# A change to a kernel

A Trainium2 kernel in raw Bass. Each change is traced through the code before it is run; then its result is given, and at the end why.

## The inputs

From the reference program:

~~~python
D_MODEL = 1024
BATCH = 1
SEQ = 256
DEPTH = 1
MLA_HEADS = 8
Q_LORA_RANK = 256
KV_LORA_RANK = 128
QK_NOPE_DIM = 64
QK_ROPE_DIM = 32
V_HEAD_DIM = 64
MLA_SCALE = (QK_NOPE_DIM + QK_ROPE_DIM) ** -0.5
Q_BLOCK = 128
RET_HEADS = 8
RET_HEAD_DIM = 64
RET_CHUNK = 128
D_MIX = MLA_HEADS * V_HEAD_DIM + RET_HEADS * RET_HEAD_DIM
D_FF = 2816
ROPE_THETA = 10000.0
EPS = 1e-6
IN_SIZES = (Q_LORA_RANK, KV_LORA_RANK, QK_ROPE_DIM,
            RET_HEADS * RET_HEAD_DIM, RET_HEADS * RET_HEAD_DIM,
            RET_HEADS * RET_HEAD_DIM, RET_HEADS * RET_HEAD_DIM)
D_IN = sum(IN_SIZES)
SPLIT_POINTS = tuple(int(s) for s in np.cumsum(IN_SIZES)[:-1])
DA_HEADS = 4
DA_HEAD_DIM = 64
DA_V_DIM = 2 * DA_HEAD_DIM
DA_QK_WIDTH = DA_HEADS * 2 * DA_HEAD_DIM
DA_WIDTH = DA_HEADS * DA_V_DIM
HB_HEADS = 4
HB_HEAD_DIM = 64
HB_WIDTH = HB_HEADS * HB_HEAD_DIM
MAX_NEG_LOGIT = 80.0
GC_HEADS = 4
GC_KEY_DIM = 32
GC_VAL_DIM = 64
GC_KEY_WIDTH = GC_HEADS * GC_KEY_DIM
GC_GATE_RANK = 16
def setup_inputs(seed=0):
    out = dict(first_inputs(seed))
    for name, value in second_inputs(seed + 1).items():
        if name != "x":
            out[name + "_2"] = value
    return out
def setup_inputs(seed=0):
    import zlib
    import numpy as np
    out = dict(_drawn_inputs(seed))
    spreads = {}
    factors = {'ffn1_norm': 5.267,
     'mix_norm': 3.255,
     'q_norm': 8.0,
     'kv_norm': 8.0,
     'ffn2_norm': 7.475,
     'final_norm': 2.731,
     'norm_mix_g_2': 3.759,
     'diff_subln_g_2': 51.918,
     'hgrn_norm_g_2': 8.0,
     'gla_gate_w2_2': 3.125,
     'gla_gate_b_2': 8.0,
     'gla_norm_g_2': 8.0,
     'norm_mlp_g_2': 8.0}
    for name, (base, spread) in spreads.items():
        noise = np.random.default_rng([zlib.crc32(name.encode()), seed]).standard_normal(out[name].shape)
        drawn = base * np.exp(spread * noise) if base else spread * noise
        out[name] = __import__('jax').numpy.asarray(drawn.astype(out[name].dtype))
    for name, factor in factors.items():
        out[name] = (out[name] * factor).astype(out[name].dtype)
    return out
~~~

## The kernel

This version passes the check below. Parts that the changes do not touch are left out, as marked.

~~~python
from contextlib import ExitStack
import numpy as np
import concourse.bass as bass
from concourse import mybir
F32 = mybir.dt.float32
F32R = mybir.dt.float32r
I32 = mybir.dt.int32
U8 = mybir.dt.uint8
ALU = mybir.AluOpType
ACT = mybir.ActivationFunctionType
AX = mybir.AxisListType
P = 128
S = 256
M = S // P
D = 1024
KD = D // P
# ... lines 17 to 25 left out
H = 8
# ... lines 27 to 30 left out
HD = 64
# ... lines 32 to 36 left out
DH = 4
NMOD = 6
LR = 16
LAM_INIT = 0.8 - 0.6 * float(np.exp(-0.3 * 0))
# ... lines 41 to 44 left out
U_UKV = U_UQ + 1
U_O = U_UKV + 1
U_F2 = U_O + 4
U_IN2 = U_F2 + U_FFN
U_LR = U_IN2 + 8
U_ATT = U_LR + 1
U_GATES = U_ATT + 6
U_UP = U_GATES + 12
U_OUT = U_UP + 4
# ... lines 54 to 65 stand in the diff
HEAD_ORDER = (0, 1, 2, 3, 4, 5, 6, 7)
def head_place(hh):
    if hh < DH:
        return (0, 2, 1, 3)[hh], 0, hh // 2, 64 * (hh % 2), 64
    return hh - DH, 1, 2, 32 * (hh - DH), 32
def build(nc, a, out):
    with ExitStack() as ctx:
# ... lines 73 to 77 left out
        def sb(name, shape, dt=F32):
            t = at(name, shape, dt, top[0])
            top[0] += (size(shape, dt) + 31) // 32 * 32
            return t
# ... lines 82 to 85 left out
        xT_hi = sb("xT_hi", [P, KD, S], F32R)
        xT_lo = sb("xT_lo", [P, KD, S], F32R)
# ... lines 88 to 99 left out
        akT = at("akT", [P, DH, S], F32, norm_row_at)
# ... lines 101 to 104 left out
        rows = sb("rows", [NROW, P])
        cols = sb("cols", [P, NROW])
# ... lines 107 to 110 left out
        lgd = sb("lgd", [P, 2, H])
        lgt = sb("lgt", [P, 2, H])
# ... lines 113 to 115 left out
        lb1 = sb("lb1", [P, 2, 2])
        lbt = sb("lbt", [P, 2, 2])
        lamp = sb("lamp", [P, 4, 64])
# ... lines 119 to 125 stand in the diff
        ss = sb("ss", [P, 2, 2, M])
        tot = sb("tot", [P, 2, M])
        rms = sb("rms", [P, M])
# ... lines 129 to 136 left out
        rowsum = sb("rowsum", [P, M, H])
        rinv = sb("rinv", [P, M, H])
        gsum = sb("gsum", [P, M, H])
        gvar = sb("gvar", [P, M, H])
        grms = sb("grms", [P, M, H])
        grstd = sb("grstd", [P, M, H])
# ... lines 143 to 157 left out
        kT = place("kT", [QK, H, S], 0)
        qf = place("qf", [P, M, H * QK], 8)
        mix_a = place("mix_a", [P, M, 512], 8)
        kf = place("kf", [P, M, H * QK], 14)
        v1 = place("v1", [P, M, H * VD], 20)
        rv = place("rv", [P, M, H * HD], 24)
        sgr = place("sgr", [P, M, H * HD], 28)
        mix_r = place("mix_r", [P, M, 512], 32)
        rqkT = place("rqkT", [P, 2, 4, S], 36)
        qT = place("qT", [QK, H, S], 36)
# ... lines 168 to 184 left out
        aqT = place("aqT", [P, DH, S], 83)
# ... lines 186 to 203 left out
        merged = place("merged", [P, M, D], 24)
# ... lines 205 to 211 left out
        def sig(name):
            if name not in named:
                named[name] = ctx.enter_context(nc.semaphore(name))
            return named[name]
# ... lines 216 to 219 left out
        def width(c):
            return {U_IN + 6: 4 * C0, U_IN + 7: 4 * C0, U_UQ: 2 * H * QK, U_UKV: D, U_LR: KD * P}.get(c, UC)
# ... lines 222 to 229 left out
        w_uq, w_ukv, w_o = blocks_of(a["w_uq"]), blocks_of(a["w_ukv"]), blocks_of(a["w_o"])
        w_ups = [blocks_of(a["w_up_a_2"]), blocks_of(a["w_up_b_2"]), blocks_of(a["w_up_c_2"])]
        w_out, w_1, w_2 = blocks_of(a["w_out_2"]), blocks_of(a["mlp_w1_2"]), blocks_of(a["mlp_w2_2"])
# ... lines 233 to 235 left out
        def _(sp):
            def load(c, pieces, i=0):
                if c >= RAW or not isinstance(i, int):
                    sp.wait_ge(lo_ready, c + 4 * i - RAW + 1)
                for dst, src in pieces:
                    sp.dma_start(dst, src).then_inc(landed[c % RAW], 16)
# ... lines 242 to 244 left out
            def kind_b(c, w, k0, n=D):
                s = slot(raw, c, 2, n)
                return [(s[:, j, :], w[:, k0 + j, 0:n]) for j in (0, 1)]
# ... lines 248 to 252 left out
            def ffn(f, u0):
                def chunk_loads(i, with_ada):
                    for w, c in ((w_gate[f], u0), (w_up[f], u0 + 2)):
                        for half in range(2):
                            k0 = 4 * half if with_ada else K_HALVES[f][half]
                            load(c + half, kind_a(c + half, w, k0, 512 * i), i)
# ... lines 259 to 265 left out
                for half in range(2):
                    c = u0 + 4 * NFULL + half
                    s = slot(raw, c, 4, 512)
                    load(c, [(s[:, :, 256 * n:256 * n + 256], w[f][:, 4 * half:4 * half + 4, 512 * NFULL:FF])
                             for n, w in enumerate((w_gate, w_up))])
                for d in range(KF // 2):
                    c = u0 + 4 * NFULL + 2 + d
                    load(c, kind_b(c, w_down[f], 2 * d))
# ... lines 274 to 280 left out
            sp.dma_start(pos_i[R_POS:R_POS + M, :], a["positions"].rearrange("b (m p) -> (b m) p", p=P))\
                .then_inc(sig("pos_in"), 16)
            sp.dma_start(x[:, :, :], a["x"].rearrange("b (m p) d -> p (b m) d", p=P)).then_inc(sig("x_in"), 16)
            def spread(dst, src, done="spread_in"):
                sp.dma_start(dst, src.partition_broadcast(P)).then_inc(sig(done), 16)
# ... lines 286 to 291 left out
            def spreads():
                spread(inv[:, :], a["inv_freq"][0, :])
                spread(lgd[:, 0, :], a["ret_decay_fwd"][0, :])
                spread(lgd[:, 1, :], a["ret_decay_bwd"][0, :])
# ... lines 296 to 302 stand in the diff
            spread(gt_row[:, 1, :], a["ada_b_2"][0, 5 * D:6 * D], "gains_in")
            for j, (n, col) in enumerate([(512, C0), (512, C0 + 512), (512, C0 + 1024), (C0, 0), (512, C0 + 1536)]):
                for half in range(2):
                    c = U_IN + 2 * j + half
                    load(c, kind_a(c, w_in, K_HALVES[1][half], col, n))
            load(U_UQ, kind_b(U_UQ, w_uq, 0, H * QK))
# ... lines 309 to 315 stand in the diff
                    c = U_IN2 + 2 * j + half if j < 4 else U_ATT + 2 * (j - 4) + half
                    load(c, kind_a(c, w_in2, 4 * half, 512 * ((j + 3) % 7)))
                if j == 3:
                    s = slot(raw, U_LR, KD, P)
                    load(U_LR, [(s[:, k:k + 4, :], w_in2[:, k:k + 4, C_LR:C_LR + P]) for k in (0, 4)])
            for j in range(6):
                for half in range(2):
                    c = U_GATES + 2 * j + half
                    load(c, kind_a(c, w_in2, 4 * half, C_LR + 2 * LR + 512 * j))
# ... lines 325 to 331 stand in the diff
                for job in range(2):
                    for half in range(2):
                        c = U_W1 + 2 * job + half
                        load(c, kind_a(c, w_1, 4 * half, 1024 * i + 512 * job), i)
            for d in range(KF2 // 2):
                load(U_W2 + d, kind_b(U_W2 + d, w_2, 2 * d))
# ... lines 338 to 341 left out
        def _(pe):
# ... lines 343 to 346 left out
            def unit_a(c, pair, k0, first, last, n=512, i=0):
                pe.wait_ge(lo_ready, c + 4 * i + 1)
                hi, lo = slot(w_hi, c, 4, n), slot(w_lo, c, 4, n)
                for m in range(M):
                    for j in range(4):
                        k = k0 + j
                        mm = three(pj[:, 2 * pair + m, 0:n], xT_hi[:, k, m * P:(m + 1) * P],
                                   xT_lo[:, k, m * P:(m + 1) * P], hi[:, j, :], lo[:, j, :],
                                   first and j == 0, last and j == 3)
                mm.then_inc(unit_done, 1)
            def job(c, pair, n=512, halves=K_HALVES[0], t=None):
                if t is not None:
                    pe.wait_ge(sig("xT_lo"), KD * t + 4)
                unit_a(c, pair, halves[0], True, False, n)
                if t is not None:
                    pe.wait_ge(sig("xT_lo"), KD * t + KD)
                unit_a(c + 1, pair, halves[1], False, True, n)
            def unit_b(c, hi_T, lo_T, k0, first, last, free=None, nk=2, n=512):
                pe.wait_ge(lo_ready, c + 1)
                hi, lo = slot(w_hi, c, nk, 2 * n), slot(w_lo, c, nk, 2 * n)
                for h in (1, 0):
                    if free:
                        free(h)
                    for m in range(M):
                        for j in range(nk):
                            k = k0 + j
                            mm = three(pj[:, 2 * h + m, 0:n], hi_T[:, k, m * P:(m + 1) * P],
                                       lo_T[:, k, m * P:(m + 1) * P], hi[:, j, h * n:(h + 1) * n],
                                       lo[:, j, h * n:(h + 1) * n], first and j == 0, last and j == nk - 1)
                    if h == 1 and last:
                        mm.then_inc(sig("half1"), 1)
                mm.then_inc(unit_done, 1)
            def turn(src, banks=range(4)):
                for b in banks:
                    for kk_ in range(2):
                        for m in range(M):
                            mm = pe.transpose(aux[:, b, kk_ * S + m * P:kk_ * S + (m + 1) * P],
                                              src(2 * b + kk_, m), ident[:, :])
                    mm.then_inc(sig("turned"), 1)
            def ffn(f, u0, t_x):
# ... lines 387 to 394 left out
                def chunk_of(i, first):
# ... lines 396 to 398 left out
                    else:
                        pe.wait_ge(sig("xT_lo"), KD * t_x + 4)
# ... lines 401 to 403 left out
                    else:
                        pe.wait_ge(sig("xT_lo"), KD * t_x + KD)
# ... lines 406 to 447 left out
            pe.transpose(pj[:, 0, 0:NROW], rows[:, :], ident[0:NROW, 0:NROW]).then_inc(sig("cols_turned"), 1)
# ... lines 449 to 475 left out
            def ret_values(h):
# ... lines 477 to 479 left out
                for m in range(M):
                    for jt in range(M):
                        mm = pe.matmul(aux[:, 2 + m, h * HD:(h + 1) * HD], rpT[:, h % 2, jt, m * P:(m + 1) * P],
                                       rv[:, jt, h * HD:(h + 1) * HD], start=(jt == 0), stop=(jt == 1))
                mm.then_inc(sig("ret_valued"), 1)
            def ret_step(s):
                if s < H:
# ... lines 487 to 514 left out
            unit_b(U_UQ, cT_hi, cT_lo, 0, True, True, r_g_read, n=384)
# ... lines 516 to 520 left out
            unit_b(U_UKV, cT_hi, cT_lo, 2, True, True, nk=1)
# ... lines 522 to 535 left out
            pe.wait_ge(sig("rpT_ready"), H)
# ... lines 537 to 564 left out
            for s in range(H + 2):
                if s < H:
                    mla_scores(s)
                if 1 <= s <= H:
# ... lines 569 to 576 stand in the diff
            pe.wait_ge(sig("x_ready"), 3)
            turn(lambda k, m: x[:, m, k * P:(k + 1) * P], (2, 3))
            pe.wait_ge(sig("x_ready"), 4)
            turn(lambda k, m: x[:, m, k * P:(k + 1) * P], (0, 1))
            ffn(1, U_F2, 3)
            pe.wait_ge(sig("xn_ready"), 1)
            turn(lambda k, m: xn[:, m, k * P:(k + 1) * P])
# ... lines 584 to 601 left out
            for k in range(KD):
                mm = three(aux[:, 0, 0:S], hi[:, k, :], lo[:, k, :], xT_hi[:, k, :], xT_lo[:, k, :],
                           k == 0, k == KD - 1)
            mm.then_inc(unit_done, 1)
            c = U_ATT
# ... lines 607 to 665 left out
            def rec_values():
                pe.wait_ge(sig("far_ready"), 1)
                for hh in HEAD_ORDER:
                    bank, kind, g, r, kd = head_place(hh)
                    for m in range(M):
                        col = kind * S + m * P
                        dst = aux[:, 2 + m, hh * HD:(hh + 1) * HD]
                        pe.matmul(dst, near[:, bank, col:col + P], v2[:, m, hh * HD:(hh + 1) * HD],
                                  start=True, stop=False)
                        mm = pe.matmul(dst, far[:, bank, col:col + P], v2[:, 1 - m, hh * HD:(hh + 1) * HD],
                                       start=False, stop=True)
                mm.then_inc(sig("rec_valued"), 1)
            def gate_unit(s):
# ... lines 679 to 685 left out
                unit_a(U_GATES + s, (j + 1) % 2, 4 * (s % 2), s % 2 == 0, s % 2 == 1)
# ... lines 687 to 700 left out
            assert 12 - LEVELS == DH - 1
            pe.wait_ge(sig("omix_ready"), 1)
            pe.wait_ge(sig("biased"), DH)
            turn(lambda k, m: omix_r[:, m, k * P:(k + 1) * P], (0, 1))
            pe.wait_ge(sig("gates_raw"), 6)
            def branch_free(n):
                def free(h):
                    if n:
                        pe.wait_ge(sig("branch_read"), 2 * n - 1 if h else 2 * n)
                return free
            pe.wait_ge(sig("xT_lo"), 5 * KD + 2)
            unit_b(U_UP, xT_hi, xT_lo, 0, True, True)
            diff_turn(DH - 1)
            diff_values(DH - 2)
            diff_values(DH - 1)
            pe.wait_ge(sig("xT_lo"), 5 * KD + 4)
            unit_b(U_UP + 1, xT_hi, xT_lo, 2, True, True, branch_free(1))
            pe.wait_ge(sig("omix_ready"), 2)
            turn(lambda k, m: omix_a[:, m, (k - 4) * P:(k - 3) * P], (2, 3))
            pe.wait_ge(sig("xT_lo"), 5 * KD + 6)
# ... lines 721 to 731 stand in the diff
                pe.wait_ge(sig("sq_ready"), n + 2 * i)
                for j in range(4):
                    for m in range(M):
# ... lines 735 to 737 left out
            def mlp_jobs(i, first):
                for par in range(2):
                    c = U_W1 + 2 * par
                    prev = not (first and par == 0)
                    if not prev:
                        pe.wait_ge(sig("xT_lo"), 7 * KD + 4)
                    unit_a(c, par, 0, True, False, i=i)
                    if not prev:
                        pe.wait_ge(sig("xT_lo"), 8 * KD)
# ... lines 747 to 752 left out
            for d in range(KF2 // 2):
# ... lines 754 to 759 left out
                unit_b(U_W2 + d, hT_hi, hT_lo, 2 * d, d == 0, d == KF2 // 2 - 1,
                       (lambda h: pe.wait_ge(sig("sq_ready"), KF2 // 4)) if d == 0 else None)
        @block.scalar
        def _(act):
            steps = [0]
            def step(ins):
                steps[0] += 1
                ins.then_inc(sig("act_step"), 1)
            def settle():
                act.wait_ge(sig("act_step"), steps[0])
            def split(c, i=0):
                act.wait_ge(landed[c % RAW], 32 * (c // RAW + 1) + 32 * i)
                if c >= SPLIT or not isinstance(i, int):
                    act.wait_ge(unit_done, c + 4 * i - SPLIT + 1)
                n = width(c)
                act.activation(w_hi[:, c % SPLIT, 0:n], raw[:, c % RAW, 0:n], ACT.Copy).then_inc(hi_ready, 1)
            def operand(t, gain=None, bias=None, order=(0, 1, 2, 3), start=0):
                for n, b in enumerate(order, start):
                    act.wait_ge(sig("turned"), 4 * t + n + 1)
                    for k in (2 * b, 2 * b + 1):
                        src, dst = aux[:, b, (k % 2) * S:(k % 2 + 1) * S], xT_hi[:, k, :]
                        if bias is not None:
                            ins = act.activation(dst, src, ACT.Identity, bias=bias[:, k:k + 1], scale=gain[:, k:k + 1])
                        elif gain is not None:
                            ins = act.activation(dst, src, ACT.Copy, scale=gain[:, k:k + 1])
                        else:
                            ins = act.activation(dst, src, ACT.Copy)
                        ins.then_inc(sig("xT_hi"), 1)
# ... lines 788 to 792 left out
            def root(n, src, dst=rms):
                act.wait_ge(sig("ss_ready"), n + 1)
                act.activation(dst[:, :], src, ACT.Sqrt, bias=eps[:, 0:1], scale=1.0 / D)\
# ... lines 796 to 802 left out
            def load_sqrt():
                act.activation(root_of_one[:, :], one[:, :], ACT.Sqrt)
# ... lines 805 to 811 left out
            def ffn(f, u0, t_stats, between=None):
                n = (NFULL + 1) * f
                def silu(i, cols=512):
                    for m in range(M):
                        ins = act.activation(chunk[:, 0, m, 0:cols], pj[:, m, 0:cols], ACT.Silu,
                                             scale=rstd[:, m:m + 1])
# ... lines 818 to 854 left out
            act.activation(cond[:, :], cols[:, R_C:R_C + KD], ACT.Silu).then_inc(sig("cond_ready"), 1)
# ... lines 856 to 862 left out
            def logs():
# ... lines 864 to 868 left out
                act.activation(lgt[:, :, :], lgt[:, :, :], ACT.Ln, bias=one[:, 0:1]).then_inc(sig("logs_out"), 1)
            ffn(0, U_F1, 0, (sines, logs))
            split(U_IN)
            operand(1, cols[:, R_MIX:R_MIX + KD], order=(2, 3, 0, 1))
# ... lines 873 to 886 left out
            for m in range(M):
                ins = act.activation(rv[:, m, :], pj[:, m, :], ACT.Copy, scale=rstd[:, m:m + 1])
# ... lines 889 to 894 left out
            for m in range(M):
                ins = act.activation(p0[:, m, :], pj[:, 2 + m, 0:C0], ACT.Copy, scale=rstd[:, m:m + 1])
# ... lines 897 to 903 left out
            step(act.activation(crms[:, :, 0], cs[:, :, 0], ACT.Sqrt, bias=eps[:, 0:1], scale=1.0 / QR))
            act.activation(crms[:, :, 1], cs[:, :, 1], ACT.Sqrt, bias=eps[:, 0:1], scale=1.0 / KVR)\
# ... lines 906 to 909 left out
            for k in range(3):
                act.activation(cT_hi[:, k, :], pj[:, 2 + k // 2, (k % 2) * S:(k % 2 + 1) * S], ACT.Copy,
                               scale=cols[:, R_Q + k:R_Q + k + 1]).then_inc(sig("cT_hi"), 1)
# ... lines 913 to 916 left out
            for m in range(M):
                ins = act.activation(sgr[:, m, :], pj[:, m, :], ACT.Silu, scale=rstd[:, m:m + 1])
# ... lines 919 to 923 left out
            for m in range(M):
                ins = act.activation(qf[:, m, :].rearrange("p (h n) -> p h n", h=2), pj[:, m:4:2, 0:384], ACT.Copy,
                                    scale=crstd[:, m, 0:1])
# ... lines 927 to 929 left out
            split(U_O)
            act.wait_ge(unit_done, U_O)
            for m in range(M):
# ... lines 933 to 935 left out
                ins = act.activation(kdst, src[:, :, :, 0:NOPE], ACT.Copy, scale=crstd[:, m, 1:2])
                ins = act.activation(vdst, src[:, :, :, NOPE:P], ACT.Copy, scale=crstd[:, m, 1:2])
            ins.then_inc(sig("kv_ready"), 1)
            split(U_O + 1)
# ... lines 940 to 944 left out
            act.activation(tmp_r[:, :, :, :].rearrange("p a m s -> p (a m s)"),
                           mix_r[:, :, :].rearrange("p m n -> p (m n)"), ACT.Square).then_inc(sig("gn_square"), 1)
            act.wait_ge(sig("gvar_ready"), 1)
            act.activation(grms[:, :, :], gvar[:, :, :], ACT.Sqrt, bias=eps[:, 0:1], scale=1.0 / HD)\
                .then_inc(sig("grms_ready"), 1)
            for h in range(H):
                act.wait_ge(sig("mla_max"), h + 1)
                if h >= 2:
                    act.wait_ge(sig("prob_turned"), h - 1)
                for m in range(M):
# ... lines 955 to 961 stand in the diff
            operand(3, cols[:, R_G2:R_G2 + KD], order=(2, 3, 0, 1))
            ffn(1, U_F2, 2)
# ... lines 964 to 980 left out
            act.activation(rms2[:, :, :], ms[:, :, :], ACT.Sqrt).then_inc(sig("rms_ready"), 1)
            operand(4, scale_m[:, :], modc[:, 0, :])
# ... lines 983 to 985 left out
            def softplus(g):
                act.wait_ge(sig("abs_z"), 1 if g.start == 0 else 2)
                step(act.activation(ee[:, :, g, :], ee[:, :, g, :], ACT.Exp, scale=-1.0))
                settle()
                act.activation(ee[:, :, g, :], ee[:, :, g, :], ACT.Ln, bias=one[:, 0:1])\
# ... lines 991 to 1011 left out
            split(U_ATT)
# ... lines 1013 to 1020 left out
            act.activation(ee[:, :, 0:2, :], ee[:, :, 0:2, :], ACT.Ln, bias=one[:, 0:1]).then_inc(sig("lb_log"), 1)
            split(U_ATT + 1)
            act.activation(lrT[:, :], aux[0:2 * LR, 0, 0:S], ACT.Copy).then_inc(sig("lrT_ready"), 1)
            split(U_ATT + 2)
            act.wait_ge(sig("gla_z"), 1)
            for d in range(2):
                ins = act.activation(zz[:, d, 2, :], aux[:, 1, d * S:(d + 1) * S], ACT.Identity,
                                    bias=cols[:, R_GB + d:R_GB + d + 1])
            ins.then_inc(sig("gla_z_read"), 1)
            def diff_exp(h):
                act.wait_ge(sig("diff_max"), h + 1)
                for j in range(2):
                    for m in range(M):
                        ins = act.activation(dmap[:, j, m, :], dmap[:, j, m, :], ACT.Exp, bias=dl[:, j, m:m + 1],
# ... lines 1035 to 1066 left out
            split(U_ATT + 3)
# ... lines 1068 to 1070 left out
            split(U_ATT + 4)
            split(U_ATT + 5)
            stage(chunk[:, 1, :, :], 1, 0, 512).then_inc(sig("staged"), 1)
            for lvl in range(1, LEVELS):
                level_exps(lvl)
                split(U_GATES + lvl - 1)
# ... lines 1077 to 1080 left out
            split(U_GATES + 8)
# ... lines 1082 to 1085 left out
            split(U_GATES + 9)
            gates_copy(3)
            split(U_GATES + 10)
            diff_exp(0)
            act.wait_ge(sig("rec_valued"), 1)
# ... lines 1091 to 1120 stand in the diff
            diff_out(3)
            act.wait_ge(sig("oa_copied"), DH)
            act.activation(sq_a[:, :, :], omix_a[:, :, :], ACT.Square).then_inc(sig("head_square"), 1)
# ... lines 1124 to 1135 stand in the diff
            split(U_W1)
            stats_by_half(4, 7)
            operand(7, scale_f[:, :], modc[:, 3, :])
# ... lines 1139 to 1171 left out
        def _(dve):
            steps = [0]
            def step(ins):
                steps[0] += 1
                ins.then_inc(sig("dve_step"), 1)
            def settle():
                dve.wait_ge(sig("dve_step"), steps[0])
            def split(c, i=0):
                dve.wait_ge(hi_ready, c + 4 * i + 1)
                n = width(c)
                dve.tensor_tensor(w_lo[:, c % SPLIT, 0:n], raw[:, c % RAW, 0:n],
                                  w_hi[:, c % SPLIT, 0:n].bitcast(F32), ALU.subtract).then_inc(lo_ready, 1)
            def operand(t, gain=None, bias=None, order=(0, 1, 2, 3), start=0):
                n = 2 * start
                for b in order:
                    for k in (2 * b, 2 * b + 1):
                        n += 1
                        src = aux[:, b, (k % 2) * S:(k % 2 + 1) * S]
                        hi, dst = xT_hi[:, k, :].bitcast(F32), xT_lo[:, k, :]
                        dve.wait_ge(sig("xT_hi"), KD * t + (n + 1) // 2 * 2)
                        if bias is not None:
                            if n > 2:
                                dve.wait_ge(sig("xT_lo"), KD * t + n - 2)
                            step(dve.tensor_scalar(biased[:, k % 2, :], src, gain[:, k:k + 1], bias[:, k:k + 1],
                                                   ALU.mult, ALU.add))
                            settle()
                            ins = dve.tensor_tensor(dst, biased[:, k % 2, :], hi, ALU.subtract)
                        else:
                            if gain is not None:
                                ins = dve.scalar_tensor_tensor(dst, src, gain[:, k:k + 1], hi, ALU.mult, ALU.subtract)
                            else:
                                ins = dve.tensor_tensor(dst, src, hi, ALU.subtract)
                        ins.then_inc(sig("xT_lo"), 1)
# ... lines 1205 to 1221 left out
            def modulation():
                dve.wait_ge(sig("mod_sum"), 1)
                for g in (0, 3):
                    ins = dve.tensor_tensor(modc[:, g:g + 2, :].rearrange("p g k -> p (g k)"),
                                            aux[:, 2, KD * g:KD * (g + 2)],
                                            cols[:, R_ADAB + KD * g:R_ADAB + KD * (g + 2)], ALU.add)
                step(ins)
                settle()
                for dst, g, r in ((scale_m, 1, R_GM2), (scale_f, 4, R_GF2)):
                    dve.scalar_tensor_tensor(dst[:, :], modc[:, g, :], 1.0, cols[:, r:r + KD], ALU.add, ALU.mult)
# ... lines 1232 to 1236 left out
            def ffn(f, u0, t_stats, between=None):
                n = (NFULL + 1) * f
                def product(i, cols=512, c0=0, pair=1):
                    dve.wait_ge(sig("silu_done"), n + i)
                    for m in range(M):
                        ins = dve.scalar_tensor_tensor(chunk[:, 1, m, 0:cols], pj[:, 2 * pair + m, c0:c0 + cols],
                                                       rstd[:, m:m + 1], chunk[:, 0, m, 0:cols], ALU.mult, ALU.mult)
# ... lines 1244 to 1294 left out
            dve.tensor_copy(rows[R_POS:R_POS + M, :], pos_i[R_POS:R_POS + M, :]).then_inc(sig("pos_row"), 1)
            dve.wait_ge(sig("cols_turned"), 1)
            dve.tensor_copy(cols[:, :], pj[:, 0, 0:NROW]).then_inc(sig("cols_ready"), 1)
            operand(0, cols[:, R_G1:R_G1 + KD])
            split(U_F1)
            def make_angles():
                dve.wait_ge(sig("spread_in"), 16 * 7)
                for m in range(M):
                    for a_ in range(2):
                        ins = dve.tensor_scalar(ang[:, a_, m, :], inv[:, :], cols[:, R_POS + m:R_POS + m + 1], None, ALU.mult)
                step(ins)
                settle()
                step(dve.tensor_scalar(turns[:, 0, :, :], ang[:, 0, :, :], 1 / TURN, None, ALU.mult))
# ... lines 1308 to 1321 left out
            def logs():
                dve.scalar_tensor_tensor(lgt[:, :, :], lgd[:, :, :], -1.0, lgd[:, :, :], ALU.mult, ALU.max)
                step(dve.tensor_tensor(lamt[:, :, :], lamp[:, 0:4:2, :], lamp[:, 1:4:2, :], ALU.mult))
                lb_cols = cols[:, R_LB:R_LB + 4].rearrange("p (d g) -> p d g", d=2)
                dve.tensor_tensor(lbt[:, :, :], lb_cols, lb_cols, ALU.subtract)
                settle()
                dve.tensor_reduce(lams[:, 0:2], lamt[:, :, :], AX.X, ALU.add).then_inc(sig("logs_in"), 1)
            def masks_and_bounds():
                dve.wait_ge(sig("ramps"), 1)
# ... lines 1331 to 1337 stand in the diff
                    dve.tensor_scalar(masks[:, lvl, :], idx_x[:, :], float(2 ** lvl), None, ALU.is_ge)
                dve.wait_ge(sig("logs_out"), 1)
                step(dve.scalar_tensor_tensor(lgd[:, :, :], lgd[:, :, :], 0.0, lgt[:, :, :], ALU.min, ALU.subtract))
                dve.scalar_tensor_tensor(lams[:, 2:3], lams[:, 1:2], -LAM_INIT, lams[:, 0:1], ALU.add, ALU.subtract)
# ... lines 1342 to 1352 left out
            operand(1, cols[:, R_MIX:R_MIX + KD], order=(2, 3, 0, 1))
# ... lines 1354 to 1371 left out
            def rotate_ret(n):
                src = pj[:, 2 * n:2 * n + 2, :]
                s4 = src.rearrange("p m (h n) -> p m h n", n=HD)
                o4 = rqk[:, n, :, :].rearrange("p m (h n) -> p m h n", n=HD)
                def heads(t):
                    return t.unsqueeze(2).to_broadcast([P, M, H, 32])
# ... lines 1378 to 1386 left out
            def decayed(h):
# ... lines 1388 to 1391 left out
                for jt in range(M):
                    ins_ = dve.scalar_tensor_tensor(rpT[:, h % 2, jt, :], aux[:, h % 2, jt * S:(jt + 1) * S],
                                                    HD ** -0.5, decay[:, h % 2, P * (1 - jt):P * (1 - jt) + S],
                                                    ALU.mult, ALU.mult)
                ins_.then_inc(sig("rpT_ready"), 1)
                if h + 2 < H:
                    dve.wait_ge(sig("rpT_ready"), h + 1)
                    decay_log(h + 2)
            def heads64(t):
                return t.unsqueeze(3).to_broadcast([P, M, H, HD])
            r4 = aux[:, 2:4, :].rearrange("p m (h n) -> p m h n", n=HD)
            mr4 = mix_r[:, :, :].rearrange("p m (h n) -> p m h n", n=HD)
            def centre():
                dve.wait_ge(sig("ret_valued"), H)
                dve.wait_ge(sig("q_rot"), 1)
                step(dve.tensor_reduce(gsum[:, :, :], r4, AX.X, ALU.add))
                settle()
                step(dve.tensor_scalar(gsum[:, :, :], gsum[:, :, :], -1.0 / HD, None, ALU.mult))
                settle()
                dve.tensor_tensor(mr4, r4, heads64(gsum[:, :, :]), ALU.add).then_inc(sig("centred"), 1)
# ... lines 1412 to 1432 left out
            step(rotate(k1, k2, k1, k2, trig[:, 0, :, 32:48], trig[:, 1, :, 32:48], mix_r[:, :, 0:16],
                        mix_r[:, :, 256:272]))
# ... lines 1435 to 1439 left out
            for k in range(3):
                dve.wait_ge(sig("cT_hi"), max(k + 1, 2))
                dve.scalar_tensor_tensor(cT_lo[:, k, :], pj[:, 2 + k // 2, (k % 2) * S:(k % 2 + 1) * S],
                                         cols[:, R_Q + k:R_Q + k + 1], cT_hi[:, k, :].bitcast(F32),
# ... lines 1444 to 1454 left out
            def mla_heads(t):
                return t.unsqueeze(2).to_broadcast([P, M, H, 16])
            def mla_temp(k):
                return mix_r[:, :, 256 * k:256 * k + 128].rearrange("p m (h n) -> p m h n", n=16)
# ... lines 1459 to 1462 left out
            split(U_O)
            split(U_O + 1)
            dve.wait_ge(sig("kv_ready"), 1)
            dve.tensor_copy(kf[:, :, :].rearrange("p m (h n) -> p m h n", n=QK)[:, :, :, NOPE:QK],
                            p0[:, :, QR + KVR:C0].unsqueeze(2).to_broadcast([P, M, H, ROPE]))\
# ... lines 1468 to 1473 left out
            dve.tensor_reduce(gvar[:, :, :].rearrange("p m h -> p (m h)"),
                              tmp_r[:, :, :, :].rearrange("p a m s -> p (a m s)").rearrange("p (x n) -> p x n", n=HD),
# ... lines 1476 to 1486 left out
            for s in range(H + 1):
                if s < H:
# ... lines 1489 to 1491 left out
                if s == 1:
                    dve.wait_ge(sig("grms_ready"), 1)
                    dve.wait_ge(sig("centred"), 1)
                    step(dve.reciprocal(grstd[:, :, :], grms[:, :, :]))
                    settle()
                    step(dve.tensor_tensor(mr4, mr4, heads64(grstd[:, :, :]), ALU.mult))
# ... lines 1498 to 1510 stand in the diff
            residual(4, U_O + 3, 1.0)
            operand(3, cols[:, R_G2:R_G2 + KD], order=(2, 3, 0, 1))
# ... lines 1513 to 1515 left out
            def gained(h):
                dve.wait_ge(sig("x_ready"), 5 + (h == 0))
                cols_h = slice(512 * h, 512 * h + 512)
                dve.tensor_tensor(xn[:, :, cols_h], x[:, :, cols_h],
                                  norm_row[:, cols_h].unsqueeze(1).to_broadcast([P, M, 512]), ALU.mult)\
# ... lines 1521 to 1550 left out
            operand(4, scale_m[:, :], modc[:, 0, :])
# ... lines 1552 to 1559 left out
            dve.tensor_scalar(qt[:, 0:2, :], qt[:, 0:2, :], HD ** -0.5, None, ALU.mult).then_inc(sig("turned_read"), 1)
# ... lines 1561 to 1566 left out
            dve.scalar_tensor_tensor(ee[:, :, 0:2, :], zz[:, :, 0:2, :], -1.0, zz[:, :, 0:2, :], ALU.mult, ALU.max)\
                .then_inc(sig("abs_z"), 1)
            split(U_LR)
# ... lines 1570 to 1580 stand in the diff
                    ins = dve.tensor_tensor(dst[:, d, 0:2, :], dst[:, d, 0:2, :],
                                            by[:, d, :].unsqueeze(2).to_broadcast([P, 2, S]), ALU.mult)
                if last:
# ... lines 1584 to 1594 left out
            split(U_ATT + 1)
            dve.wait_ge(sig("lb_log"), 1)
            step(dve.tensor_tensor(ll[:, :, 0:2, :], ll[:, :, 0:2, :], ee[:, :, 0:2, :], ALU.add))
            split(U_ATT + 2)
# ... lines 1599 to 1601 left out
            split(U_ATT + 3)
# ... lines 1603 to 1607 left out
            split(U_ATT + 4)
            dve.wait_ge(sig("blocks_turned"), 4)
            dve.tensor_scalar(aqT[:, :, :].rearrange("p h s -> p (h s)"), banks(2), HD ** -0.5, None, ALU.mult)\
                .then_inc(sig("turned_read"), 1)
            split(U_ATT + 5)
# ... lines 1613 to 1619 stand in the diff
                dve.scalar_tensor_tensor(dmap[:, :, :, :].rearrange("p j m s -> p j (m s)"),
                                         dist[:, :, :].rearrange("p m s -> p (m s)").unsqueeze(1)
                                         .to_broadcast([P, 2, M * S]),
                                         -(2.0 ** (-8.0 * (h + 1) / DH)), aux[:, 0:2, :], ALU.mult, ALU.add)\
                    .then_inc(sig("biased"), 1)
# ... lines 1625 to 1630 stand in the diff
                step(dve.tensor_scalar(dr[:, 1, :], dr[:, 1, :], lams[:, 2:3], None, ALU.mult))
                for m in range(M):
                    step(dve.tensor_scalar(dmap[:, 0, m, :], dmap[:, 0, m, :], dr[:, 0, m:m + 1], None, ALU.mult))
                settle()
                for m in range(M):
                    ins_ = dve.scalar_tensor_tensor(dmap[:, 0, m, :], dmap[:, 1, m, :], dr[:, 1, m:m + 1],
                                                    dmap[:, 0, m, :], ALU.mult, ALU.add)
                ins_.then_inc(sig("diff_w"), 1)
            def read_level(n):
# ... lines 1640 to 1642 left out
                else:
                    dve.wait_ge(sig("level_read"), n)
                    ins_ = dve.copy_predicated(near[:, :, :].rearrange("p b (x t) -> p (b x) t", t=P),
                                               masks[:, n - 1, :].unsqueeze(1).to_broadcast([P, 16, P]),
# ... lines 1647 to 1651 left out
            for lvl in range(1, LEVELS):
# ... lines 1653 to 1660 left out
                split(U_GATES + lvl - 1)
                read_level(lvl - 1)
            split(U_GATES + 8)
            for n in range(2):
                v = og[:, :, n * S:(n + 1) * S].rearrange("p m (h n) -> p m h n", n=HD)
                ins = dve.tensor_tensor(v, v, headg[:, n, :].unsqueeze(1).unsqueeze(1).to_broadcast([P, M, DH, HD]),
                                        ALU.mult)
# ... lines 1668 to 1674 stand in the diff
            dve.wait_ge(sig("head_rms"), 1)
            step(dve.reciprocal(grstd[:, :, :], rinv[:, :, :]))
            settle()
            orec = omix_r[:, :, :].rearrange("p m (h n) -> p m h n", n=HD)
# ... lines 1679 to 1690 stand in the diff
                for h in (1, 0):
                    if h:
                        dve.wait_ge(sig("half1"), 6 + i)
                    else:
                        dve.wait_ge(unit_done, (U_UP + 1, U_UP + 2, U_UP + 4)[i])
                    src = pj[:, 2 * h:2 * h + 2, :]
                    g = gates[:, :, n * D + 512 * h:n * D + 512 * h + 512]
                    dst = merged[:, :, 512 * h:512 * h + 512]
                    if i == 0:
                        dve.tensor_tensor(dst, src, g, ALU.mult).then_inc(sig("branch_read"), 1)
                    else:
                        dve.tensor_tensor(g, src, g, ALU.mult).then_inc(sig("branch_read"), 1)
                        dve.wait_ge(sig("branch_read"), 2 * i + (h == 0) + 1)
                        ins_ = dve.tensor_tensor(dst, dst, g, ALU.add)
                        if i == 2:
                            ins_.then_inc(sig("merged"), 1)
# ... lines 1707 to 1712 stand in the diff
            dve.wait_ge(sig("head_rms"), 2)
# ... lines 1714 to 1731 stand in the diff
            def gated_residual(n, n_half1, last_unit, temp):
                for h in (1, 0):
                    if h:
# ... lines 1735 to 1739 left out
                    g = gt_row[:, n, 512 * h:512 * h + 512].unsqueeze(1).to_broadcast([P, M, 512])
# ... lines 1741 to 1743 left out
            gated_residual(0, 9, U_OUT + 3, part)
            normalise(4, 2)
            operand(7, scale_f[:, :], modc[:, 3, :])
# ... lines 1747 to 1783 left out
        def _(pool):
            steps = [0]
            def step(ins):
                steps[0] += 1
                ins.then_inc(sig("pool_step"), 1)
            def settle():
                pool.wait_ge(sig("pool_step"), steps[0])
# ... lines 1791 to 1796 left out
            pool.memset(eps[:, :], EPS).then_inc(sig("consts"), 1)
# ... lines 1798 to 1846 left out
~~~

## The check

Each version is built for the chip and then run in the instruction-level simulator with its race detector on. The run must end, and the outputs must be finite and agree with the reference within bounds. A version can fail by a data race, a semaphore race, a deadlock, NaN or inf, wrong values, a read of memory that it has not written, or a refusal by the build. The simulator fills memory that was never written with NaN and refuses most reads of bytes that still belong to an earlier tile.

## Change 1, to the kernel above

~~~diff
--- before.py
+++ after.py
@@ -54,12 +54,13 @@
 U_W1 = U_OUT + 4
 U_W2 = U_W1 + 16
 U_END = U_W2 + KF2 // 2
-R_G1, R_MIX, R_G2, R_GM2, R_GF2, R_ADAB, R_C, R_POS, R_Q, R_KV, R_LB, R_GB = (
-    0, 8, 16, 24, 32, 40, 88, 96, 98, 100, 101, 105)
-NROW = 107
+R_G1, R_MIX, R_G2, R_GM2, R_GF2, R_ADAB, R_C, R_POS, R_Q, R_KV, R_LB, R_GB, R_SUB = (
+    0, 8, 16, 24, 32, 40, 88, 96, 98, 100, 101, 105, 107)
+NROW = 108
 ROWS = [("ffn1_norm", R_G1, KD), ("mix_norm", R_MIX, KD), ("ffn2_norm", R_G2, KD), ("norm_mix_g_2", R_GM2, KD),
         ("norm_mlp_g_2", R_GF2, KD), ("ada_b_2", R_ADAB, 6 * KD), ("c_2", R_C, KD), ("q_norm", R_Q, 2),
-        ("kv_norm", R_KV, 1), ("hgrn_lb_logits_2", R_LB, 4), ("gla_gate_b_2", R_GB, 2)]
+        ("kv_norm", R_KV, 1), ("hgrn_lb_logits_2", R_LB, 4), ("gla_gate_b_2", R_GB, 2),
+        ("diff_subln_g_2", R_SUB, 1)]
 C_LR = 3 * 512 + 5 * 256 + 2 * 128 + 2 * 256
 K_HALVES = ((0, 4), (4, 0))
 LEVELS = 9
@@ -119,7 +120,7 @@
         lamt = sb("lamt", [P, 2, 64])
         lams = sb("lams", [P, 4])
         headg = sb("headg", [P, 2, 64])
-        subg = sb("subg", [P, P])
+        subg = sb("subg", [P, KD])
         eps = sb("eps", [P, 1])
         root_of_one = sb("root_of_one", [P, 1])
         one = sb("one", [P, 1])
@@ -296,7 +297,6 @@
                 spread(lamp[:, :, :].rearrange("p a b -> p (a b)"), a["diff_lambda_2"].rearrange("l a b -> (l a b)"))
                 spread(headg[:, 0, :], a["hgrn_norm_g_2"][0, :])
                 spread(headg[:, 1, :], a["gla_norm_g_2"][0, :])
-                spread(subg[:, :], a["diff_subln_g_2"][0, :])
             ffn(0, U_F1)
             spread(norm_row[:, :], a["final_norm"], "gains_in")
             spread(gt_row[:, 0, :], a["ada_b_2"][0, 2 * D:3 * D], "gains_in")
@@ -309,7 +309,7 @@
             s = raw[:, U_UKV % RAW, :]
             load(U_UKV, [(s[:, n:n + 512], w_ukv[:, 0, n:n + 512]) for n in (0, 512)])
             for d in range(4):
-                load(U_O + d, kind_b(U_O + d, w_o, 2 * d))
+                load(U_O + d, kind_b(U_O + d, w_o, 2 * ((d + 2) % 4)))
             ffn(1, U_F2)
             for j in range(7):
                 for half in range(2):
@@ -325,7 +325,7 @@
             for c, n, k in ((U_UP, 1, 0), (U_UP + 1, 2, 0), (U_UP + 2, 0, 0), (U_UP + 3, 0, 2)):
                 load(c, kind_b(c, w_ups[n], k))
             for d in range(4):
-                load(U_OUT + d, kind_b(U_OUT + d, w_out, 2 * d))
+                load(U_OUT + d, kind_b(U_OUT + d, w_out, 2 * ((d + 2) % 4)))
             sp.wait_ge(sig("diff_scored"), DH)
             sp.dma_start(norm_row[:, :], a["final_norm_g_2"].partition_broadcast(P)).then_inc(sig("row2_in"), 16)
             with sp.Fori(0, KF2 // 8) as i:
@@ -569,8 +569,11 @@
                     mla_prob_turn(s - 1)
                 if s >= 2:
                     mla_values(s - 2)
+                if s == H:
+                    pe.wait_ge(sig("mix_ready"), 1)
+                    turn(lambda k, m: mix_r[:, m, k * P:(k + 1) * P], (0, 1))
             pe.wait_ge(sig("mix_ready"), 2)
-            turn(lambda k, m: (mix_a if k < 4 else mix_r)[:, m, (k % 4) * P:(k % 4 + 1) * P])
+            turn(lambda k, m: mix_a[:, m, (k - 4) * P:(k - 3) * P], (2, 3))
             for d in range(4):
                 pe.wait_ge(sig("xT_lo"), 2 * KD + 2 * d + 2)
                 unit_b(U_O + d, xT_hi, xT_lo, 2 * d, d == 0, d == 3)
@@ -721,11 +724,15 @@
             unit_b(U_UP + 2, xT_hi, xT_lo, 4, True, False, branch_free(2))
             pe.wait_ge(sig("xT_lo"), 5 * KD + 8)
             unit_b(U_UP + 3, xT_hi, xT_lo, 6, False, True)
-            pe.wait_ge(sig("merged"), 2)
-            turn(lambda k, m: merged[:, m, k * P:(k + 1) * P])
+            pe.wait_ge(sig("merged"), 1)
+            turn(lambda k, m: merged[:, m, k * P:(k + 1) * P], (2, 3))
             for d in range(4):
+                if d == 1:
+                    pe.wait_ge(sig("merged"), 2)
+                    turn(lambda k, m: merged[:, m, k * P:(k + 1) * P], (0, 1))
                 pe.wait_ge(sig("xT_lo"), 6 * KD + 2 * d + 2)
-                unit_b(U_OUT + d, xT_hi, xT_lo, 2 * d, d == 0, d == 3)
+                unit_b(U_OUT + d, xT_hi, xT_lo, 2 * ((d + 2) % 4), d == 0, d == 3,
+                       (lambda h: pe.wait_ge(sig("branch_read"), 6 - h)) if d == 0 else None)
             pe.wait_ge(sig("xn_ready"), 2)
             turn(lambda k, m: xn[:, m, k * P:(k + 1) * P])
             def mlp_turn(par, i, n):
@@ -955,7 +962,8 @@
                     ins = act.activation(prob[:, h % 2, m, :], aux[:, h % 2, m * S:(m + 1) * S], ACT.Exp,
                                          bias=mx[:, h % 2, m:m + 1], accum_out=rowsum[:, m, h:h + 1])
                 ins.then_inc(sig("mla_exp"), 1)
-            operand(2)
+            operand(2, order=(0, 1))
+            operand(2, order=(2, 3), start=2)
             split(U_O + 2)
             split(U_O + 3)
             split(U_F2)
@@ -1091,30 +1099,31 @@
             act.activation(omix_r[:, :, :], aux[:, 2:4, :], ACT.Copy).then_inc(sig("rec_copied"), 1)
             act.wait_ge(sig("rec_copied"), 1)
             act.activation(sq_r[:, :, :], omix_r[:, :, :], ACT.Square).then_inc(sig("head_square"), 1)
-            act.wait_ge(sig("head_sums"), 1)
-            act.activation(rinv[:, :, :], gsum[:, :, :], ACT.Sqrt, bias=eps[:, 0:1], scale=1.0 / HD)\
-                .then_inc(sig("head_rms"), 1)
             split(U_GATES + 11)
             diff_copies(0)
             diff_exp(1)
             act.wait_ge(unit_done, U_GATES + 10)
             gates_copy(4)
-            split(U_UP)
             diff_copies(1)
             diff_out(0)
             diff_exp(2)
+            act.wait_ge(sig("head_sums"), 1)
+            act.activation(rinv[:, :, :], gsum[:, :, :], ACT.Sqrt, bias=eps[:, 0:1], scale=1.0 / HD)\
+                .then_inc(sig("head_rms"), 1)
+            split(U_UP)
             act.wait_ge(unit_done, U_UP)
             gates_copy(5)
             diff_copies(2)
+            operand(5, order=(0, 1))
             diff_exp(3)
             diff_out(1)
-            operand(5, order=(0, 1))
             act.wait_ge(sig("gates_raw"), 6)
             def sigmoid(n):
                 v = gates[:, :, n * D:(n + 1) * D]
                 act.activation(v, v, ACT.Sigmoid).then_inc(sig("gates_ready"), 1)
+            split(U_UP + 1)
             sigmoid(1)
-            split(U_UP + 1)
+            split(U_UP + 2)
             diff_copies(3)
             diff_out(2)
             sigmoid(2)
@@ -1124,12 +1133,11 @@
             act.wait_ge(sig("head_sums"), 2)
             act.activation(grms[:, :, 0:DH], gvar[:, :, 0:DH], ACT.Sqrt, bias=eps[:, 0:1], scale=1.0 / P)\
                 .then_inc(sig("head_rms"), 1)
-            split(U_UP + 2)
-            operand(5, order=(2, 3), start=2)
+            operand(5, subg, order=(2, 3), start=2)
             sigmoid(0)
             split(U_UP + 3)
             split(U_OUT)
-            operand(6)
+            operand(6, order=(2, 3, 0, 1))
             split(U_OUT + 1)
             split(U_OUT + 2)
             split(U_OUT + 3)
@@ -1331,7 +1339,8 @@
                 dve.scalar_tensor_tensor(dist[:, :, :], dist_r[:, :, :], -1.0, dist_r[:, :, :], ALU.mult, ALU.max)
                 dve.tensor_scalar(reach[:, 0, :], rel[:, :], 0.0, None, ALU.max)
                 dve.tensor_scalar(reach[:, 1, :], rel[:, :], -1.0, 0.0, ALU.mult, ALU.max)
-                dve.tensor_scalar(subg[:, :], subg[:, :], 1.0 - LAM_INIT, None, ALU.mult)
+                dve.tensor_scalar(subg[:, 4:KD], cols[:, R_SUB:R_SUB + 1].to_broadcast([P, 4]), 1.0 - LAM_INIT, None,
+                                  ALU.mult)
                 step(dve.tensor_tensor(idx_x[:, :], idx_i[:, 0, :], idx_i[:, 1, :], ALU.bitwise_xor))
                 settle()
                 for lvl in range(7):
@@ -1498,13 +1507,14 @@
                     settle()
                     dve.tensor_tensor(mix_r[:, :, :], mix_r[:, :, :], sgr[:, :, :], ALU.mult)\
                         .then_inc(sig("mix_ready"), 1)
+            operand(2, order=(0, 1))
             dve.wait_ge(sig("mla_valued"), H)
             step(dve.reciprocal(rinv[:, :, :], rowsum[:, :, :]))
             settle()
             dve.tensor_tensor(mix_a[:, :, :].rearrange("p m (h n) -> p m h n", n=HD),
                               pj[:, 0:2, :].rearrange("p m (h n) -> p m h n", n=HD), heads64(rinv[:, :, :]),
                               ALU.mult).then_inc(sig("mix_ready"), 1)
-            operand(2)
+            operand(2, order=(2, 3), start=2)
             split(U_O + 2)
             split(U_O + 3)
             split(U_F2)
@@ -1570,11 +1580,11 @@
             dve.wait_ge(sig("softplus"), 1)
             step(dve.scalar_tensor_tensor(ll[:, :, 0:2, :], zz[:, :, 0:2, :], 0.0, ee[:, :, 0:2, :], ALU.min,
                                           ALU.subtract))
+            split(U_ATT)
             settle()
             dve.tensor_tensor(kk[:, :, 0:2, :], ll[:, :, 0:2, :], zz[:, :, 0:2, :], ALU.subtract)
             dve.tensor_scalar(ee[:, :, 0:2, :], zz[:, :, 0:2, :], -1.0, 80.0, ALU.mult, ALU.min)\
                 .then_inc(sig("log_k"), 1)
-            split(U_ATT)
             dve.wait_ge(sig("k_exp"), 1)
             for dst, by, last in ((kk, lb1, False), (ee, lb, True)):
                 for d in range(2):
@@ -1613,7 +1623,7 @@
             dve.wait_ge(sig("normed"), 1)
             dve.wait_ge(sig("blocks_turned"), 5)
             dve.tensor_copy(akT[:, :, :].rearrange("p h s -> p (h s)"), banks(0)).then_inc(sig("turned_read"), 1)
-            def diff_softmax(h):
+            def diff_bias(h):
                 dve.wait_ge(sig("diff_scored"), h + 1)
                 if h:
                     dve.wait_ge(sig("diff_turned"), h)
@@ -1625,6 +1635,7 @@
                 dve.wait_ge(sig("biased"), h + 1)
                 dve.tensor_reduce(dl[:, :, :], dmap[:, :, :, :], AX.X, ALU.max, negate=True)\
                     .then_inc(sig("diff_max"), 1)
+            def diff_combine(h):
                 dve.wait_ge(sig("diff_exp"), h + 1)
                 step(dve.reciprocal(dr[:, :, :], dr[:, :, :]))
                 settle()
@@ -1668,7 +1679,12 @@
             step(ins)
             split(U_GATES + 9)
             split(U_GATES + 10)
-            diff_softmax(0)
+            diff_bias(0)
+            diff_combine(0)
+            diff_bias(1)
+            split(U_GATES + 11)
+            diff_combine(1)
+            diff_bias(2)
             dve.wait_ge(sig("head_square"), 1)
             dve.tensor_reduce(gsum[:, :, :], sq_r[:, :, :].rearrange("p m (h n) -> p m h n", n=HD), AX.X, ALU.add)\
                 .then_inc(sig("head_sums"), 1)
@@ -1679,12 +1695,11 @@
             step(dve.tensor_tensor(orec, orec, heads64(grstd[:, :, :]), ALU.mult))
             settle()
             dve.tensor_tensor(omix_r[:, :, :], omix_r[:, :, :], og[:, :, :], ALU.mult).then_inc(sig("omix_ready"), 1)
-            split(U_GATES + 11)
-            diff_softmax(1)
+            diff_combine(2)
+            diff_bias(3)
             split(U_UP)
-            diff_softmax(2)
-            diff_softmax(3)
             operand(5, order=(0, 1))
+            diff_combine(3)
             split(U_UP + 1)
             def branch(i, n):
                 dve.wait_ge(sig("gates_ready"), i + 1)
@@ -1707,6 +1722,7 @@
                         else:
                             step(ins_)
             branch(0, 1)
+            split(U_UP + 2)
             dve.wait_ge(sig("head_square"), 2)
             dve.tensor_reduce(gvar[:, :, 0:DH], sq_a[:, :, :].rearrange("p m (h n) -> p m h n", n=P), AX.X, ALU.add)\
                 .then_inc(sig("head_sums"), 1)
@@ -1714,18 +1730,15 @@
             step(dve.reciprocal(grstd[:, :, 0:DH], grms[:, :, 0:DH]))
             settle()
             oa = omix_a[:, :, :].rearrange("p m (h n) -> p m h n", n=P)
-            step(dve.tensor_tensor(oa, oa, grstd[:, :, 0:DH].unsqueeze(3).to_broadcast([P, M, DH, P]), ALU.mult))
-            settle()
-            dve.tensor_tensor(oa, oa, subg[:, :].unsqueeze(1).unsqueeze(1).to_broadcast([P, M, DH, P]), ALU.mult)\
+            dve.tensor_tensor(oa, oa, grstd[:, :, 0:DH].unsqueeze(3).to_broadcast([P, M, DH, P]), ALU.mult)\
                 .then_inc(sig("omix_ready"), 1)
-            split(U_UP + 2)
-            operand(5, order=(2, 3), start=2)
+            operand(5, subg, order=(2, 3), start=2)
             branch(1, 2)
             split(U_UP + 3)
             settle()
             split(U_OUT)
             branch(2, 0)
-            operand(6)
+            operand(6, order=(2, 3, 0, 1))
             for d in range(1, 4):
                 split(U_OUT + d)
             split(U_W1)
~~~

### Trace

1. The hunks, in order.
 - Constants: R_SUB = 107, NROW 107 to 108, and one more ROWS entry for diff_subln_g_2.
 - `subg` shrinks from [P, P] to [P, KD].
 - SP: the line `spread(subg[:, :], ...)` leaves `spreads()`.
 - SP: `w_o` and `w_out` blocks load in the order 2*((d+2)%4); sem `landed`.
 - PE: `mix_r` turns into aux banks 0,1 at s == H, and `mix_a` into banks 2,3.
 - PE: `merged` turns in two halves, with a new `branch_read` wait at U_OUT.
 - ACT: operand(2) is split, the `head_rms` root moves after diff_exp(2), splits of U_UP.. move, operand(5, subg), operand(6) order 2,3,0,1.
 - DVE: `subg` is built from `cols`; operand(2) is split; split(U_ATT) moves up; diff_softmax becomes diff_bias and diff_combine; the subg multiply leaves `oa`; operand orders match ACT.

2. Row count. ROWS entries cover 0..107 without a gap: R_GB = 105 takes 105 and 106, and R_SUB = 107 takes one row. `rows` is [108, P], `ident[0:NROW, 0:NROW]` fits in 128, and `pj[:, 0, 0:108]` fits one bank. The loading loop over ROWS and the count it waits on are left out.

3. New `subg`. DVE writes columns 4..7 from `cols[:, 107:108]`, copied after `cols_turned`. operand(5, subg, order=(2, 3)) reads k = 4, 5, 6, 7, all written. Columns 0..3 are never written and never read. Feature k*128+p of mix_a's head block needs gain p, which is what a per-partition column gives; scaling after the transpose equals scaling `oa` before it.

4. The removed DMA. Which waits count it? `spread` has `done="spread_in"` and adds 16 per call. Before the change, calls in `spreads()` with the default name are: inv, lgd 0, lgd 1, lamp, headg 0, headg 1, subg. That is 7 calls, 112. The other printed calls, `norm_row` and `gt_row`, name "gains_in". After the change the calls are inv, lgd, lgd, lamp, headg, headg: 6 calls, 96.

5. The reader: in `make_angles`, `dve.wait_ge(sig("spread_in"), 16 * 7)` asks for 112. No hunk touches that line: the DVE hunks start at 1331, after it, and the preceding hunk lies in ACT. The Trainium skill's DMA page says that a completed DMA brings its whole increment of 16, with nothing further after that. So the semaphore stops at 96 and DVE waits at 112. Could an unprinted line add the missing 16? Lines 286 to 291 are left out, but the passing code already totals exactly 7 from printed calls, so a hidden eighth would not have fitted an exact wait. The suspicion therefore stands on printed lines.

6. What depends on it. DVE is in order. Behind the wait are the angles, `logs`, and masks_and_bounds; ACT's `logs` wait on DVE's work, and PE needs further `lo_ready` from DVE. Nothing before the wait can be supplied by those later instructions. The engines stop with DMA increments exhausted. The remaining places follow briefly.

7. w_o order. xT block k = 0..3 is now mix_r, which is rows 512.. of the concatenation, block rows 4..7. d = 0 loads w_o rows 4,5 against xT k 0,1; d = 1 loads 6,7 against 2,3; d = 2 loads 0,1 against k 4,5; d = 3 loads 2,3 against 6,7. The products pair correctly. `xT_lo` waits 2*KD+2, +4, +6, +8 follow bank order 0,1,2,3.

8. operand(2, order=(2, 3), start=2): ACT waits `turned` 4*2+2+1 = 11 and then 12; DVE starts with n = 4, so its first `xT_hi` target is 16+6 = 22. Both equal the counts after four tiles. PE turns banks 0,1 after `mix_ready` 1, at s == H; ACT reaches operand(2) only after its last exp of `prob`, before the last value step. Aux banks 0,1 held scores, and exp h = 7 reads bank 1: the turn at s = 8 follows mla_prob_turn(7) on PE, which needs that exp's output, so the scores have been read, provided the left-out turn waits for `mla_exp`.

9. w_out. Load and unit both use 2*((d+2)%4): d = 0 takes rows and k 4,5. Branch h = 1 comes first and fills merged columns 512..1023, which are k 4..7 and banks 2,3, so `merged` 1 is enough. d == 1 waits `merged` 2 and turns banks 0,1. U_OUT d = 0 writes pj pair 1 after `branch_read` 5 and pair 0 after 6; branch i = 2 gives 5 at h = 1 and 6 at h = 0. Those waits replace the dropped `merged` 2 at the first unit.

10. Diff chain for cycles. DVE goes bias0, combine0, bias1, split G+11, combine1, bias2, head sums; ACT goes exp0, copies0, exp1, copies1, out0, exp2, `head_sums` wait. exp2 needs `diff_max` 3 from bias2, which precedes the head sums, so those two engines do not cross. PE's placement of diff_turn 0..2 is left out, as are the addresses of `sq_r`, which now lives longer.

11. U_UP splits keep c order on both engines (U_UP, +1, +2, +3), so `hi_ready` thresholds c+1 keep their meaning. ACT's earlier split(U_UP + 2) needs earlier units only; the value of SPLIT is left out.

12. Weighing. The reorderings of w_o, w_out, and the turns agree by count. The one certain fault is the unchanged 112 on `spread_in` against six remaining DMAs worth 96, met during the first ffn on every schedule, before any of the later reordered code. The forecast is that DVE never passes `make_angles` and the run hangs.

Verdict before the run: it deadlocks (chance of passing: 4 in 100).

### Result

The version deadlocked.

~~~text
DeadlockException: Deadlock detected!
simulate(): machine quiescent with 65 timeline(s) still parked — deadlock:
  core 0 I-252: parked on SemWait { wait: SyncWait { sync_type: semaphore, id: 105, ant_name: Some("lo_ready"), wait_mode: sem_ge_reg, wait_value: None, wait_reg: Some("SP_tmp_249") }, receive_overhead_ns: 0 }
  core 0 I-4580: parked on SemWait { wait: SyncWait { sync_type: semaphore, id: 194, ant_name: Some("angles"), wait_mode: sem_ge_imm, wait_value: Some(1), wait_reg: None }, receive_overhead_ns: 8 }
  core 0 I-5487: parked on SemWait { wait: SyncWait { sync_type: semaphore, id: 110, ant_name: Some("spread_in"), wait_mode: sem_ge_imm, wait_value: Some(112), wait_reg: None }, receive_overhead_ns: 7 }
[cut]
~~~

## Trying a fix

Step 5 of the trace found this fault. The message shows the DVE wait of `make_angles` parked on `spread_in` at 112, where six remaining `spread` calls give 96; `angles` at 1 and SP's `lo_ready` wait are parked behind it. The count has to become 16 * 6.

~~~diff
--- before.py
+++ after.py
@@ -1307,5 +1307,5 @@
             split(U_F1)
             def make_angles():
-                dve.wait_ge(sig("spread_in"), 16 * 7)
+                dve.wait_ge(sig("spread_in"), 16 * 6)
                 for m in range(M):
                     for a_ in range(2):
~~~

Six `spread` calls keep the default name and add 96, so the wait for 96 passes only when all six have landed. The remaining risk is a fault that the hang hid: the moved turns and `unit_done` or `turned` counts, the place of `diff_turn` in the left-out lines, or bytes of `sq_r` reused while the head sums now come later. The traced orders agree by count, which favours a pass. Chance of passing: 66 in 100.

The patched version passed the check.

The run confirms the count: with 96 asked, the check passes, in the simulator only, as the patched version was not run on a chip. The patch cures the fault and gives up nothing of the change: the wait still covers all six remaining transfers. No other printed wait names `spread_in`. The moved turns, splits and operand orders passed together; no run tested one of those hunks alone.

## Why change 1 failed

The rule is arithmetic in the code: a wait on a semaphore must not exceed the sum of its increments. The Trainium skill's DMA page states that a DMA raises its semaphore by 16 in all. Before the change, the seventh call, `spread(subg[:, :], a["diff_subln_g_2"][0, :])`, made the sum equal to the wait.

A chip would hang as well, since nothing would supply the last 16 (not run).

The trace in hindsight. The forecast was right, and by the true cause: steps 4 and 5 decided it.

Step 2 is false at "ROWS entries cover 0..107 without a gap": ROWS has no entry for R_POS, and rows 96 and 97 are filled from `pos_i` by `dve.tensor_copy(rows[R_POS:R_POS + M, :], pos_i[R_POS:R_POS + M, :])`.

Step 3 is false at "mix_a's head block": the gain goes to `omix_a`, through `operand(5, subg, order=(2, 3), start=2)`.

Step 8 is false at "Both equal the counts after four tiles": `turned` 11 means the third bank of that operand, and `xT_hi` 22 means 16 + 6, six tiles.

Step 5 is false at "a hidden eighth would not have fitted an exact wait": the wait is a `wait_ge`, which passes at 112 or more, and an increment that it does not count is safe when it is ordered after the wait or after the increments that the wait counted. The passing code alone did not rule out such a call.

Steps 5, 8, 10 and 11 lean in part on left-out lines. The first result settles step 5's doubt about lines that might add the missing 16, and the patched version's pass settles, in the simulator, the orders in steps 7 to 11.

To carry over. When a change removes an instruction that increments a shared semaphore, recount the increments that remain and compare the total with every wait on that name, including waits on lines that the diff does not touch.
